# A change to a kernel

A Trainium2 kernel in Tile. Each change is traced through the code before it is run; then its result is given, and at the end why.

## The inputs

From the reference program:

~~~python
D_MODEL = 1024
BATCH = 1
SEQ = 256
DEPTH = 2
BRANCH_WIDTH = D_MODEL // 2
N_BRANCHES = 4
ATT_HEADS = 8
ATT_KV_HEADS = 2
ATT_HEAD_DIM = BRANCH_WIDTH // ATT_HEADS
ROT_DIM = ATT_HEAD_DIM // 4
ROPE_THETA = 500000.0
IDX_HEADS = 4
IDX_HEAD_DIM = 64
INDEX_TOPK = 256
Q_BLOCK = 128
RWKV_HEAD = 64
RWKV_HEADS = BRANCH_WIDTH // RWKV_HEAD
RWKV_DECAY_LORA = 32
RWKV_A_LORA = 32
RWKV_GATE_LORA = 96
RWKV_GN_EPS = 64e-5
POOL_WINDOWS = (2, 4, 8, 16)
POOL_GROUPS = len(POOL_WINDOWS)
POOL_GROUP_DIM = BRANCH_WIDTH // POOL_GROUPS
RET_HEADS = 8
RET_KEY_DIM = BRANCH_WIDTH // 2 // RET_HEADS
RET_VALUE_DIM = BRANCH_WIDTH // RET_HEADS
RET_CHUNK = 128
RET_THETA = 10000.0
RET_GN_EPS = 1e-6
D_FF = 4 * D_MODEL
NORM_EPS = 1e-5
A_COLS = (ATT_HEADS * ATT_HEAD_DIM, ATT_KV_HEADS * ATT_HEAD_DIM, ATT_KV_HEADS * ATT_HEAD_DIM,
          IDX_HEADS * IDX_HEAD_DIM, IDX_HEAD_DIM, IDX_HEADS)
C_COLS = (BRANCH_WIDTH,)
N_A = sum(A_COLS)
N_B = sum(B_COLS)
N_C = sum(C_COLS)
def setup_inputs(seed=0):
    out = dict(first_inputs(seed))
    for name, value in second_inputs(seed + 1).items():
        if name != "x":
            out[name + "_2"] = value
    return out
def setup_inputs(seed=0):
    import zlib
    import numpy as np
    out = dict(_drawn_inputs(seed))
    spreads = {}
    factors = {'rwkv_w2': 2.946,
     'rwkv_a0': 2.865,
     'rwkv_k_k': 2.706,
     'norm_mix_2': 6.007,
     'norm_ffn_2': 4.68,
     'gdn_a_log_2': 3.624,
     'gdn_o_norm_2': 8.0,
     'mla_q_norm_2': 8.0,
     'mla_kv_norm_2': 8.0,
     'final_norm_2': 2.958}
    for name, (base, spread) in spreads.items():
        noise = np.random.default_rng([zlib.crc32(name.encode()), seed]).standard_normal(out[name].shape)
        drawn = base * np.exp(spread * noise) if base else spread * noise
        out[name] = jnp.asarray(drawn.astype(out[name].dtype))
    for name, factor in factors.items():
        out[name] = (out[name] * factor).astype(out[name].dtype)
    return out
~~~

## The kernel

This version passes the check below. Parts that the changes do not touch are left out, as marked.

~~~python
import math
from contextlib import ExitStack
import numpy as np
import concourse.bacc as _bacc
import concourse.bass as bass
import concourse.tile as tile
from concourse import mybir
from concourse.bass_utils import run_bass_kernel_spmd
import concourse._compat as _compat
def _quiet(*args, **kwargs):
    pass
_compat.warn_once_per_call_stack = _quiet
# ... lines 13 to 17 left out
F = mybir.dt.float32
R = mybir.dt.float32r
# ... lines 20 to 24 left out
OP = mybir.AluOpType
AX = mybir.AxisListType
PSUM = bass.MemoryType.PSUM
P = 128
S = 256
# ... lines 30 to 37 left out
def chunks_t(w):
    k, n = w.shape
    return w.reshape(2, 4, P, n // 256, 256).transpose(3, 0, 2, 1, 4).reshape(-1, P, 4, 256)
# ... lines 41 to 52 left out
def constants():
    p = np.arange(P)
    h8 = np.arange(8)
    ident = np.eye(P)
# ... lines 57 to 97 left out
MODS = (([(0, 0, 32)], 5.0), ([(0, 32, 48), (1, 0, 8)], 6.6), ([(1, 8, 24)], 8.0), ([(1, 24, 48)], 4.0))
# ... lines 99 to 107 left out
PV2 = _lay([("nm", 8), ("nf", 8), ("mb", 48), ("gd", 2), ("cv", 48), ("on", 1), ("qn", 4), ("kn", 2)])
def pack(a):
# ... lines 110 to 117 left out
    qcols = np.concatenate([rng(A + h * 64, 64) for h in hp])
# ... lines 119 to 122 left out
    fc = np.concatenate(fc)
    tc_ = np.concatenate([qcols, rng(A + 512, 256), rng(A + 768, 256), rng(Dd, 1024)])
    o["wf"] = f(np.stack([chunks_f(w_in[l][:, fc]) for l in range(L)]))
    o["wt"] = f(np.stack([chunks_t(w_in[l][:, tc_]) for l in range(L)]))
    pvs, sms = [], []
    for l in range(L):
        mu = a["rwkv_mu"][l]
        m = lambda s, n: mu[s - B:s - B + n]
        mu1 = np.concatenate([m(gd0, 96), m(wd0, 32)])[:, None]
        mu2 = np.zeros((P, 1), np.float32)
        mu2[:32, 0] = m(ad0, 32)
        pvs.append(np.concatenate([
# ... lines 135 to 137 left out
            cols(a["ret_gn_g"][l]), cols(a["gate_b"][l].reshape(-1)), cols(a["mlp_norm_g"][l])], 1))
        sm = np.zeros((P, 1536), np.float32)
# ... lines 140 to 142 left out
        sm[:, 1024:] = a["pool_w"][l].transpose(1, 0, 2).reshape(P, 512)
        sms.append(sm)
    o["pv1"] = f(np.stack(pvs))
    o["sm1"] = f(np.stack(sms))
    wb = a["w_branch"].reshape(L, 4, W, D).copy()
    rows = np.concatenate([rng(h * 64, 64) for h in hp])
    wb[:, 0] = wb[:, 0][:, rows]
    o["wb"] = f(wb.reshape(L, 4, 4, P, 4, 2, P).transpose(0, 1, 4, 3, 5, 2, 6))
# ... lines 151 to 153 left out
    o["x"] = f(a["x"].reshape(S, D))
    o["pos"] = f(np.stack([a["positions"].reshape(S), a["positions_2"].reshape(S)]).astype(np.int32)
                 .reshape(2, 2, P).transpose(2, 0, 1))
    o["fin1"] = f(a["final_norm_g"].reshape(1, D))
    o["cst"], o["cst1"], o["msk"] = CARR, LARR, MARR
    o["c"] = f(a["c_2"].reshape(1, D))
    o["modw"] = f(a["mod_w_2"].reshape(L, D, 48, P).transpose(0, 2, 3, 1))
    hw = a["hy_w_in_2"][0]
    ba = np.zeros((D, P), np.float32)
    ba[:, 0:4] = hw[:, 2048:2052]
    ba[:, 32:36] = hw[:, 2052:2056]
    o["hyf"] = f(np.concatenate([chunks_f(ba), chunks_f(hw[:, :2048])], 0))
# ... lines 166 to 172 stand in the diff
    o["uqn"] = f(uq[:, :, :128].reshape(4, P, 4, 2, P).transpose(2, 1, 3, 0, 4))
    o["uqr"] = f(uq[:, :, 128:].reshape(4, P, 2, 256).transpose(2, 1, 0, 3))
    o["ukn"] = f(uk[:, :, :128].reshape(2, P, 2, 4, P).transpose(2, 1, 3, 0, 4))
    o["ukv"] = f(uk[:, :, 128:].reshape(2, P, 2, 512).transpose(2, 1, 0, 3))
    o["mlo"] = f(chunks_r(a["mla_w_out_2"][0]))
    o["wq"] = f(np.stack([chunks_f(a["peer_w_q_2"][l]) for l in range(L)]))
    o["sk"] = f(a["peer_sub_keys_2"].reshape(L, 2, 8, P, P).transpose(0, 1, 4, 2, 3))
    o["pu"] = f(a["peer_u_2"].reshape(L, P, P, 8, P).transpose(0, 1, 4, 3, 2))
    o["pw"] = f(a["peer_v_2"].reshape(L, P, P, D))
    o["fin2"] = f(cols(a["final_norm_2"]))
    pv = []
    for l in range(L):
# ... lines 185 to 189 left out
        d["cv"] = a["gdn_conv_2"][0].reshape(4, 12, P).transpose(2, 1, 0).reshape(P, 48)
        d["on"] = cols(a["gdn_o_norm_2"][0])
        d["qn"] = cols(a["mla_q_norm_2"][0])
        d["kn"] = cols(a["mla_kv_norm_2"][0])
        pv.append(np.concatenate([d[k] for k in PV2 if k != "_n"], 1))
    o["pv2"] = f(np.stack(pv))
    return o
class Plan:
    LAG = 0.3
    def __init__(s, tc):
# ... lines 200 to 203 left out
        s.last = 0.0
        s.floor = 0.0
        s.after = {}
# ... lines 207 to 211 left out
    def alloc(s, key, bufs, ap):
# ... lines 213 to 221 left out
        q.append(name)
# ... lines 223 to 239 left out
    def cost(s, eng, op, out, ins):
        n = max([out.free_size()] + [x.free_size() for x in ins])
        if eng == "PE":
            n = out.free_size()
            if op == "matmul" and ins[-1].dtype == R:
# ... lines 245 to 278 left out
        on = [x for x in aps if x.tensor.name in s.born]
# ... lines 280 to 293 left out
                s.seen.setdefault(x.tensor.name, {})[s.box(x)] = f + (0.0 if eng == "PE" else s.LAG)
        s.last = max(s.last, f + s.LAG)
# ... lines 296 to 317 left out
        s.tensor = Noted(plan, nc.tensor, "PE")
# ... lines 319 to 322 left out
class K:
    def __init__(s, ctx, tc, I, O, upto):
        s.ctx, s.tc, s.I, s.O, s.upto = ctx, tc, I, O, upto
        s.plan = Plan(tc)
# ... lines 327 to 333 left out
    def pool(s, name, bufs=1, space=None, ctx=None):
        kw = dict(space=space) if space is not None else {}
        return (ctx or s.ctx).enter_context(s.tc.tile_pool(name=name, bufs=bufs, **kw))
    def t(s, pool, shape, dt=F, tag="t", bufs=None):
        s.n += 1
        kw = dict(bufs=bufs) if bufs is not None else {}
        y = pool.tile(shape, dt, tag=tag, name=f"{tag}_{s.n}", **kw)
        s.plan.alloc((id(pool), tag), bufs or (4 if pool in (s.pmm, s.psm) else 1), y)
        return y
    def mm(s, shape=(P, 512)):
        return s.t(s.pmm, list(shape), F, "mm")
    def sm(s, shape=(P, 512)):
        return s.t(s.psm, list(shape), F, "sm")
    def load_w(s, src, shape):
        if s.pre:
            return s.pre.pop(0)
        nc = s.nc
        n = 1
        for k in shape:
            n *= k
        raw = s.t(s.ring, [P, 1024], F, "raw", bufs=s.RAW)[:, :n]
        hi = s.t(s.ring, [P, 1024], R, "hi", bufs=s.HI)[:, :n]
        lo = s.t(s.ring, [P, 1024], R, "lo", bufs=s.HI)[:, :n]
        nc.sync.dma_start(raw, src)
        nc.scalar.copy(hi, raw)
        s.count += 1
        eng = nc.gpsimd if s.count % 4 < s.POOL4 else nc.vector
        eng.tensor_tensor(lo, raw, hi.bitcast(F), op=OP.subtract)
        v = lambda x: x.rearrange("p (a b) -> p a b", b=shape[-1]) if len(shape) == 2 else \
            x.rearrange("p (a b c) -> p a b c", b=shape[1], c=shape[2])
        return v(hi), v(lo)
    def mm3(s, out, lh, ll, rh, rl, start, stop):
        m = s.nc.tensor.matmul
        m(out, lh, rh, start=start, stop=False)
        m(out, lh, rl, start=False, stop=False)
        m(out, ll, rh, start=False, stop=stop)
    def split(s, hi, lo, src, eng=None):
        s.nc.scalar.copy(hi, src)
        s.nc.vector.tensor_tensor(lo, src, hi.bitcast(F), op=OP.subtract)
    def rsqrt(s, out, v, tmp, wide=None):
        nc = s.nc
        nc.vector.tensor_scalar(out.bitcast(I32), v.bitcast(I32), -0.5, 1597463007.0, op0=OP.mult, op1=OP.add)
        for i in range(3):
            nc.vector.scalar_tensor_tensor(tmp, out, -0.5, out, op0=OP.mult, op1=OP.mult)
            nc.vector.tensor_tensor(tmp, tmp, v, op=OP.mult)
            if i == 2 and wide is not None:
                m = wide.shape[-1]
                w = lambda x: x.to_broadcast(list(x.shape[:-1]) + [m])
                nc.vector.scalar_tensor_tensor(wide, w(tmp), 1.5, w(out), op0=OP.add, op1=OP.mult)
            else:
                nc.vector.scalar_tensor_tensor(out, tmp, 1.5, out, op0=OP.add, op1=OP.mult)
    def setup(s):
        nc, I = s.nc, s.I
        s.RAW, s.HI = 3, 3
        s.count, s.POOL4 = 0, 0
        s.pst = s.pool("pst")
# ... lines 390 to 395 left out
        s.ss = [None, None]
# ... lines 397 to 403 left out
        s.ident = s.c["ident"]
# ... lines 405 to 407 left out
        nc, I = s.nc, s.I
# ... lines 409 to 444 left out
        nc, I = s.nc, s.I
# ... lines 446 to 459 left out
    def rstd(s, t, eps):
        nc = s.nc
        v, h, y, z = (s.t(s.pst, [P, 1], F, f"rs{i}", bufs=2) for i in range(4))
        ss = s.ss[t]
# ... lines 464 to 470 left out
    def norm_T(s, pool, eps, scale, bias=None, pre=()):
        nc = s.nc
        hi = s.t(s.pst, [P, 8, S], R, "hT", bufs=1)
        lo = s.t(s.pst, [P, 8, S], R, "lT", bufs=1)
        ps = [s.mm((P, 2, S)) for k2 in range(4)]
        for t in range(2):
            rs = s.rstd(t, eps)
# ... lines 478 to 505 left out
        nc, I = s.nc, s.I
# ... lines 507 to 516 left out
    def final(s, fw, eps, out=None):
        nc = s.nc
        for t in range(2):
            rs = s.rstd(t, eps)
# ... lines 521 to 536 left out
    MARGIN = 0.2
    def run(s, gen):
        for _ in gen:
            pass
    def weave(s, *gens):
        live = [[g, 0.0, None] for g in gens]
        while live:
            best = None
            for e in live:
                if e[2] is not None and not e[2]():
                    continue
                if e[1] <= s.plan.pe + 0.05:
                    best = e
                    break
                if best is None or e[1] < best[1]:
                    best = e
            s.plan.last, s.plan.dve, best[1], best[2] = 0.0, 0.0, 0.0, None
            try:
                r = next(best[0])
            except StopIteration:
                live.remove(best)
                continue
            if r is None:
                best[1] = s.plan.last + s.MARGIN
            elif callable(r):
                best[2] = r
            else:
                best[1] = r
# ... lines 565 to 568 left out
    def layer1(s, l):
        nc, I, b1 = s.nc, s.I, s.b1
        v = s.pvs(l)
        sm = s.t(b1, [P, 1536], F, "smw", bufs=1)
        s.h = s.norm_T(b1, 1e-5, v["an"], pre=[I["wf"][l][i] for i in range(2)])
        s.plan.floor = s.plan.pe + 6
        nc.sync.dma_start(sm, I["sm1"][l])
        s.plan.floor = 0.0
        s.wf, s.wt = I["wf"][l], I["wt"][l]
        s.run(s.lora(v, sm))
        if l == 0:
            s.plan.floor = s.plan.pe
# ... lines 581 to 587 left out
            s.l = {k: late[:, o:o + n] for k, (o, n) in LOFF.items()}
            s.plan.floor = 0.0
        s.mg = s.t(b1, [P, 8, S], F, "mg", bufs=1)
        o_b = s.o_pair()
        s.done = [None] * 4
        s.merged = 0
        s.gated = []
# ... lines 595 to 601 stand in the diff
            mh = s.t(b1, [P, 4, S], R, "o4", bufs=s.O4)
            ml = s.t(b1, [P, 4, S], R, "o4", bufs=s.O4)
            for k in range(0, 4, 2):
                m2 = s.mg[:, 4 * i + k:4 * i + k + 2, :]
                nc.scalar.mul(mh[:, k:k + 2, :], m2, 0.5)
                nc.vector.scalar_tensor_tensor(ml[:, k:k + 2, :], m2, 0.5, mh[:, k:k + 2, :].bitcast(F),
                                               op0=OP.mult, op1=OP.subtract)
# ... lines 609 to 611 left out
        s.weave(s.modulate(*MODS[l]), s.mlp(l, h))
    def others(s, v, sm):
        for n, f in enumerate((lambda o: s.poolb(v, sm, o), s.dsa, lambda o: s.ret(v, o))):
# ... lines 615 to 617 left out
            yield from f(o)
            s.done[n] = o
    def f_cols(s, i, n=2):
        ps = s.mm((P, n, S))
        for j in range(n):
            yield from s.hold()
            w = s.load_w(s.wf[i + j].rearrange("p a b -> p (a b)"), (8, P))
            yield from s.proj_f(ps[:, j, :], w, s.h)
            s.held = False
        return ps
    def t_cols(s, i):
        ps = [s.mm((P, 256)) for t in range(2)]
        for half in range(2):
            yield from s.hold()
            w = s.load_w(s.wt[2 * i + half].rearrange("p a b -> p (a b)"), (4, 256))
            for t in range(2):
                sl = slice(t * P, (t + 1) * P)
                for j in range(4):
                    k = 4 * half + j
                    s.mm3(ps[t], s.h[0][:, k, sl], s.h[1][:, k, sl], w[0][:, j, :], w[1][:, j, :], k == 0, k == 7)
                    if j % 2:
                        yield 0.0
            s.held = False
        return ps
    def acc4(s):
        return [[s.sm() for n in range(2)] for t in range(2)]
    def rows_step(s, acc, items, start, stop):
        last = len(items) - 1
        for t in range(2):
            q = slice(t * P, (t + 1) * P)
            for i, (ah, al, w) in enumerate(items):
                for n in range(2):
                    c = slice(n * 512, (n + 1) * 512)
                    s.mm3(acc[t][n], ah[:, q], al[:, q], w[0][:, c], w[1][:, c], start and i == 0, stop and i == last)
    def add_acc(s, acc, g=None, pool=None):
        nc = s.nc
        for t in range(2):
            for n in (1, 0) if g is not None else (0, 1):
                c = slice(n * 512, (n + 1) * 512)
# ... lines 657 to 659 left out
                elif n:
                    y = s.t(pool, [P, 512], F, "o2", bufs=s.O2) if pool else s.y_alloc()
# ... lines 662 to 668 left out
    def rows_out(s, items, g=None, pool=None):
        acc = s.acc4()
        n = len(items)
        for i in range(0, n, 2):
            ws = []
            for ah, al, src in items[i:i + 2]:
                w = s.load_w(src, (1, 1024))
                ws.append((ah, al, (w[0][:, 0, :], w[1][:, 0, :])))
            if i < n - 2:
                for j, x in enumerate(ws):
# ... lines 679 to 682 left out
    def mlp(s, l, h):
        nc, I, b1 = s.nc, s.I, s.b1
        acc = s.acc4()
        q = []
        def down():
            j, ah, al = q.pop(0)
            ws = []
            for i in range(2):
                w = s.load_w(I["dn"][l][2 * j + i], (1, 1024))
                ws.append((ah[:, i, :], al[:, i, :], (w[0][:, 0, :], w[1][:, 0, :])))
# ... lines 693 to 698 left out
        for j in range(16):
            ps = s.mm((P, 2, S))
            for i in range(2):
                w = s.load_w(I["up"][l][2 * j + i].rearrange("p a b -> p (a b)"), (8, P))
                yield from s.proj_f(ps[:, i, :], w, h)
            r = s.t(b1, [P, 2, S], F, "gate", bufs=s.GATE)
            ah = s.t(b1, [P, 2, S], R, "o2", bufs=s.O2)
            al = s.t(b1, [P, 2, S], R, "sq", bufs=s.SQ)
# ... lines 707 to 709 left out
            q.append((j, ah, al))
            if j >= 1:
                yield from down()
        while q:
            yield from down()
        s.add_acc(acc)
    def gates(s, v):
        nc = s.nc
        for n in range(4):
            if n >= 2 and s.merged < n - 1:
                yield lambda: s.merged >= n - 1
            br = MERGE[n]
# ... lines 722 to 728 stand in the diff
                g.append(gt)
                yield 0.0
            s.gated.append(g)
    def merges(s, l):
        nc, b1 = s.nc, s.b1
        for n in range(4):
            if s.done[n] is None or len(s.gated) <= n:
                yield lambda: s.done[n] is not None and len(s.gated) > n
            oh, ol = s.done[n]
            for i, gt in enumerate(s.gated[n]):
                ps = s.mm((P, 2, S))
                yield from s.hold()
                w = s.load_w(s.I["wb"][l][MERGE[n]][i].rearrange("p a b c -> p (a b c)"), (2, 4, P))
                for j in range(2):
                    for k in range(4):
                        s.mm3(ps[:, j, :], w[0][:, j, k, :], w[1][:, j, k, :], oh[:, k, :], ol[:, k, :], k == 0, k == 3)
                        if k % 2:
                            yield 0.0
                s.held = False
                m = s.mg[:, 2 * i:2 * i + 2, :]
                if n == 0:
                    nc.vector.scalar_tensor_tensor(m, gt, 1.0, ps, op0=OP.add, op1=OP.mult)
                else:
                    nc.vector.scalar_tensor_tensor(gt, gt, 1.0, ps, op0=OP.add, op1=OP.mult)
# ... lines 753 to 758 stand in the diff
        return s.t(s.pst, [P, 2 * D], F, "x", bufs=1)
    def get_x(s):
        s.x = s.t(s.pst, [P, 2, D], F, "x", bufs=1)
        s.nc.sync.dma_start(s.x, s.xd)
    def o_pair(s):
        return (s.t(s.b1, [P, 4, S], R, "oh", bufs=s.OB), s.t(s.b1, [P, 4, S], R, "ol", bufs=s.OB))
    MIXP = 0
    ACT4, GPACE, SELP = 2, 2.0, 1
    OB, O4, O2, RA, SQ, GATE, UM = 2, 5, 4, 14, 6, 4, 1
    def o4(s, shape):
        return s.t(s.b1, [P] + list(shape), F, "o4", bufs=s.O4)
    def o2(s, shape):
        return s.t(s.b1, [P] + list(shape), F, "o2", bufs=s.O2)
    def ra(s, shape=(S,)):
        return s.t(s.b1, [P] + list(shape), F, "ra", bufs=s.RA)
    def poolb(s, v, sm, o):
# ... lines 775 to 780 left out
        for i in range(2):
            ps = yield from s.f_cols(14 + 2 * i)
# ... lines 783 to 789 left out
        for g in range(4):
            sh = 1 << (g + 1)
            nc.vector.scalar_tensor_tensor(res[:, g, 16:], y[:, g, pad + 16:], 1.0 / sh, pc[:, g, pad + 16:],
                                           op0=OP.mult, op1=OP.subtract)
            tt(res[:, g, :16], y[:, g, pad:pad + 16], p16[:, g, :], op=OP.mult)
            tt(res[:, g, :16], res[:, g, :16], pc[:, g, pad:pad + 16], op=OP.subtract)
# ... lines 796 to 800 left out
        for i in range(2):
# ... lines 802 to 805 left out
            for j in range(2):
                g = 2 * i + j
                nc.scalar.activation(oh[:, g, :], ps[:, j, :], AF.Copy, scale=v["ps"][:, g:g + 1])
                nc.vector.scalar_tensor_tensor(ol[:, g, :], ps[:, j, :], v["ps"][:, g:g + 1], oh[:, g, :].bitcast(F),
                                               op0=OP.mult, op1=OP.subtract)
            yield
    def rope(s, pool, x, t, H, half, c0):
        tt = s.nc.gpsimd.tensor_tensor
        cos = s.cos[:, t, c0:c0 + half][:, None, :].to_broadcast([P, H, half])
        sin = s.sin[:, t, c0:c0 + half][:, None, :].to_broadcast([P, H, half])
        x1 = x[:, :, :half]
        x2 = x[:, :, half:2 * half]
        u = s.t(pool, [P, 2, H * half], F, "o2", bufs=s.O2)
        w = s.t(pool, [P, 2, H * half], F, "o2", bufs=s.O2)
        r = lambda a: a.rearrange("p (h d) -> p h d", h=H)
        tt(r(u[:, 0, :]), x1, cos, op=OP.mult)
        tt(r(u[:, 1, :]), x2, cos, op=OP.mult)
        tt(r(w[:, 0, :]), x2, sin, op=OP.mult)
        tt(r(w[:, 1, :]), x1, sin, op=OP.mult)
        tt(x1, r(u[:, 0, :]), r(w[:, 0, :]), op=OP.subtract)
        tt(x2, r(u[:, 1, :]), r(w[:, 1, :]), op=OP.add)
    def dsa(s, o):
        nc, b1 = s.nc, s.b1
# ... lines 829 to 833 left out
        for i in range(4):
            pst = yield from s.t_cols(i)
# ... lines 836 to 850 left out
        for k2 in range(4):
# ... lines 852 to 859 left out
        for t in range(2):
            nk = (t + 1) * P
            q = slice(t * P, (t + 1) * P)
            acc = None
            for e in range(2):
                ps = s.sm((P, 2, S))
                rows = slice(e * 64, e * 64 + 64)
# ... lines 867 to 888 left out
            for g in range(2):
                p = s.o4((4, S))
                rows = slice(g * 64, g * 64 + 64)
                per = 512 // nk
# ... lines 893 to 905 left out
    def attend1(s, p, H, t, vs, oh, ol, alloc):
        nc = s.nc
        pT = []
        for kt in range(t + 1):
            ps = s.sm((P, H, P))
            for b in range(H):
                nc.tensor.transpose(ps[:, b, :], p[:, b, kt * P:(kt + 1) * P], s.ident)
            y = alloc((H, P))
            nc.scalar.copy(y, ps)
            pT.append(y)
            yield
        ps = s.sm((P, H, P))
        for b in range(H):
            for kt in range(t + 1):
                nc.tensor.matmul(ps[:, b, :], vs(b, kt), pT[kt][:, b, :], start=kt == 0, stop=kt == t)
        nc.scalar.copy(oh, ps)
        nc.vector.tensor_tensor(ol, ps, oh.bitcast(F), op=OP.subtract)
        yield
# ... lines 924 to 926 left out
        for kt in range(t + 1):
# ... lines 928 to 934 left out
        ps = s.sm((P, H, P))
        for kt in range(t + 1):
# ... lines 937 to 939 left out
        nc.vector.tensor_tensor(ol, ps[rows], oh.bitcast(F), op=OP.subtract)
        yield
    def softmax(s, pool, p, H, nk, scale=1.0):
        nc = s.nc
        mx = s.t(pool, [P, 8], F, "mx", bufs=2)
        sm = s.t(pool, [P, 8], F, "sx", bufs=2)
        nc.vector.tensor_reduce(mx[:, :H], p[:, :, :nk], axis=AX.X, op=OP.max)
        nc.vector.tensor_scalar(mx[:, :H], mx[:, :H], -scale, None, op0=OP.mult)
        for b in range(H):
            nc.scalar.activation(p[:, b, :nk], p[:, b, :nk], AF.Exp, bias=mx[:, b:b + 1], scale=scale,
                                 accum_out=sm[:, b:b + 1])
        nc.vector.reciprocal(sm[:, :H], sm[:, :H])
        for b in range(H):
            nc.vector.tensor_scalar(p[:, b, :nk], p[:, b, :nk], sm[:, b:b + 1], None, op0=OP.mult)
    def ret(s, v, o_out):
        nc, b1 = s.nc, s.b1
# ... lines 956 to 959 left out
        for i in range(4):
            pst = yield from s.t_cols(4 + i)
# ... lines 962 to 971 left out
        for k2 in range(2):
# ... lines 973 to 984 left out
        ps = s.sm((P, 2, 64))
# ... lines 986 to 995 left out
        for e in range(4):
            rows = slice(e * 32, e * 32 + 32)
# ... lines 998 to 1010 left out
        for i in range(2):
            ps = s.sm((P, 2, S))
            for j in range(2):
                for e in range(2):
                    h = 2 * (i + 2 * j) + e
                    for c in range(2):
# ... lines 1017 to 1019 left out
                        if c == 1:
                            rows = slice((h % 4) * 32, (h % 4) * 32 + 32)
# ... lines 1022 to 1042 left out
        ps = s.sm((P, n, S))
        for j in range(n):
            nc.tensor.matmul(ps[:, j, :], s.c["bd64"], y[:, j, :], start=True, stop=True)
        nc.vector.tensor_tensor(y, y, ps, op=OP.subtract)
# ... lines 1047 to 1049 left out
        ps = yield from s.head_rsqrt(pool, sq, 1 / 64.0, eps)
        nc.vector.tensor_tensor(y, y, ps, op=OP.mult)
    def head_rsqrt(s, pool, sq, scale, eps, floor=None):
        nc = s.nc
        n = sq.shape[1]
        ps = s.sm((P, 2, n, 2))
# ... lines 1056 to 1058 left out
        v, rs, tm = (s.t(pool, [P, 4 * n, 1], F, f"h{i}", bufs=2) for i in range(3))
        ps = ps.rearrange("p t n e -> p (t n e)")[:, :, None]
# ... lines 1061 to 1068 left out
        ps = s.sm((P, n, S))
# ... lines 1070 to 1075 left out
        nc, b1 = s.nc, s.b1
# ... lines 1077 to 1082 left out
        ps = yield from s.f_cols(0)
# ... lines 1084 to 1086 left out
        ps = s.sm((P, 2, P))
# ... lines 1088 to 1104 left out
    def rwkv_block(s, B, v, sm, o):
        nc, b1 = s.nc, s.b1
# ... lines 1107 to 1117 left out
        ps = yield from s.f_cols(i0)
        nc.scalar.copy(raw[:, 0:2, 1:], ps)
        ps = yield from s.f_cols(i0 + 2, 1)
# ... lines 1121 to 1131 left out
        ps = s.sm((P, S))
        nc.tensor.matmul(ps, sm[96:, B * P:(B + 1) * P], d1[96:, :], start=True, stop=True, tile_position=(96, 0))
        ACT(sg, ps, AF.Tanh, bias=vc("w0"), scale=0.5)
        TS(sg, sg, 0.5, 0.5, op0=OP.mult, op1=OP.add)
        ps = s.sm((P, S))
        nc.tensor.matmul(ps, sm[:32, 512 + B * P:512 + (B + 1) * P], d2, start=True, stop=True)
        ACT(a, ps, AF.Tanh, bias=vc("a0"), scale=0.5)
# ... lines 1139 to 1144 left out
        ps = yield from s.head_rsqrt(b1, sq, 1.0, 0.0, floor=1e-24)
# ... lines 1146 to 1152 left out
        ch = lambda z: z.rearrange("p (c t) -> p c t", c=2)
# ... lines 1154 to 1164 left out
        ACT(e3, x, AF.Exp, scale=-KAPPA)
        ACT(e2, x, AF.Exp, scale=KAPPA)
        ACT(e1, xm, AF.Exp, scale=-KAPPA)
        ACT(m1s, m1s, AF.Exp, scale=-KAPPA)
# ... lines 1169 to 1182 left out
        ps = s.sm((P, S))
        nc.tensor.matmul(ps, s.c["bd64"], rk[:, 0, :], start=True, stop=True)
        bonus = ra()
        STT(bonus, ps, 64.0, vv, op0=OP.mult, op1=OP.mult)
# ... lines 1187 to 1199 left out
        for u in range(4):
            c, e = divmod(u, 2)
            cc = slice(c * P, (c + 1) * P)
            rows = slice(e * 64, e * 64 + 64)
# ... lines 1204 to 1215 left out
        for c in range(2):
            cc = slice(c * P, (c + 1) * P)
            rhs = s.t(b1, [P, 2, 64], F, "rhs", bufs=4)
            for e in range(2):
                rows = slice(e * 64, e * 64 + 64)
# ... lines 1221 to 1232 left out
            if c == 0:
                ps = s.sm((P, 64))
                for e in range(2):
                    rows = slice(e * 64, e * 64 + 64)
# ... lines 1237 to 1242 left out
            for e in range(2):
                rows = slice(e * 64, e * 64 + 64)
                nc.tensor.matmul(ps[rows], Vt[:, c, rows], um[:, 2 * c + e, 3, :], start=True, stop=False)
                nc.tensor.matmul(ps[rows], U[:, e, :], um[:, 2 * c + e, 1, :], start=False, stop=c == 0)
                if c == 1:
                    nc.tensor.matmul(ps[rows], m1[rows, :], kr[rows, c, 1, :], start=False, stop=True)
            nc.scalar.copy(yt[:, 0, cc], ps)
            yield
        yield from s.head_norm(b1, yt, 64e-5, ra)
        yield 0.0
        ps = s.sm((P, S))
# ... lines 1254 to 1257 left out
        TT(y, y, ps, op=OP.mult)
        s.split(oh[:, B, :], ol[:, B, :], y)
        yield
    def tri_inverse(s, pool, nLT, box):
        nc = s.nc
        n = nLT.shape[1]
        idb = s.ident[:, None, :].to_broadcast([P, n, P])
# ... lines 1265 to 1268 left out
        for lev in range(7):
# ... lines 1270 to 1276 left out
            for u in range(n):
                if lev == 0:
                    nc.tensor.transpose(ps[:, u, :], nLT[:, u, :], s.ident)
# ... lines 1280 to 1298 left out
            yield s.plan.ready(x)
        yield s.plan.ready(xt)
        box.append(xt)
    def block2(s):
        nc, I = s.nc, s.I
        s.O4 = 3
        for l in range(2):
            with ExitStack() as ctx:
                s.b1 = b = s.pool(f"mix{l}", ctx=ctx)
                sc, sh, g = s.mod_cols(b, l, 0)
                s.h = s.norm_T(b, 1e-6, sc, sh, pre=[I["mlt"][0], I["mlt"][1]] if l else [I["hyf"][0]])
                o = (s.t(b, [P, 8, S], R, "ohh", bufs=1), s.t(b, [P, 8, S], R, "oll", bufs=1))
                if l == 0:
                    s.hybrid(o)
# ... lines 1313 to 1319 stand in the diff
            if s.upto == f"b2l{l}_mix":
                return
            with ExitStack() as ctx:
                s.peer(s.pool(f"peer{l}", ctx=ctx), l)
            if s.upto == f"b2l{l}":
# ... lines 1325 to 1330 stand in the diff
        sg = s.t(s.b1, [P, D], F, "o4", bufs=s.O4)
# ... lines 1332 to 1339 stand in the diff
                nc.sync.dma_start(raw, s.I["modw"][l][j])
                nc.vector.scalar_tensor_tensor(raw, raw, 1.0, s.cond, op0=OP.mult, op1=OP.mult,
                                               accum_out=s.mod[l][:, j:j + 1])
                yield s.plan.pe + pace
            nc.vector.tensor_tensor(s.mod[l][:, a:b], s.mod[l][:, a:b], s.pv2[l]["mb"][:, a:b], op=OP.add)
    def mod_cols(s, pool, l, half):
# ... lines 1346 to 1350 left out
    def row_of(s, row, col):
        nc = s.nc
        for i in range(2):
            ps = s.mm((P, 4, P))
            for j in range(4):
                c = col[:, 4 * i + j:4 * i + j + 1]
                nc.tensor.matmul(ps[:, j, :], c.to_broadcast([P, P]), s.ident, start=True, stop=True)
            nc.scalar.copy(row[:, i * 512:(i + 1) * 512], ps.rearrange("p j c -> p (j c)"))
        return row
    def hybrid(s, o):
        s.wf, s.wt = s.I["hyf"], s.I["hyt"]
        s.condition()
        s.weave(s.gdn(o), s.moba(o), s.modulate(*MODS[2]))
    def gdn(s, o):
        nc, b1 = s.nc, s.b1
# ... lines 1366 to 1371 left out
        ps = yield from s.f_cols(0, 1)
        ps = ps[:, 0, :]
# ... lines 1374 to 1376 left out
        r4 = slice(32, 36)
        ACT(bg[0:4], ps[0:4], AF.Tanh, scale=0.5)
# ... lines 1379 to 1381 left out
        ACT(ab[r4], ab[r4], AF.Exp, scale=-1.0)
# ... lines 1383 to 1396 left out
        for c in range(4):
            cc = slice(c * 64, (c + 1) * 64)
# ... lines 1399 to 1423 left out
        ps = s.sm((P, 2, 4))
# ... lines 1425 to 1429 left out
        def unit(x, n, scale, eps):
            ps = s.sm((P, 2, n))
            for b in range(n):
                sq = t1("sil1", (S,), 2)
                ACT(sq, x[:, b, :], AF.Square)
                for t in range(2):
                    nc.tensor.matmul(ps[:, t, b:b + 1], sq[:, t * P:(t + 1) * P], s.ones, start=True, stop=True)
                yield 0.0
            vv, rs, tm = (s.t(b1, [P, 2, 8], F, k)[:, :, :n] for k in ("g8v", "g8r", "g8t"))
            TS(vv, ps, scale, eps, op0=OP.mult, op1=OP.add)
            s.rsqrt(rs, vv, tm)
            yield
            return rs
# ... lines 1443 to 1447 left out
        rs = yield from unit(y, 8, 0.25, 1e-6)
# ... lines 1449 to 1453 left out
        of = t1("of", (4, S), 1)
        for hp in range(2):
# ... lines 1456 to 1459 left out
            for hh in range(2):
# ... lines 1461 to 1468 left out
                ch = lambda z: z.rearrange("p (c t) -> p c t", c=2)
# ... lines 1470 to 1541 left out
        rs = yield from unit(of, 4, 1 / 128.0, 1e-6)
        on = t1("onh", (1,), 1)
        TS(on, v["on"], 0.5, None, op0=OP.mult)
        for h in range(0, 4, 2):
            ps = s.sm((P, 2, S))
            spread(ps, rs, h)
# ... lines 1548 to 1552 left out
    def moba(s, o):
        nc, b1 = s.nc, s.b1
        qkv = [s.t(b1, [P, 2, 4, P], F, f"mq{i}") for i in range(3)]
        for i in range(6):
            pst = yield from s.t_cols(i)
            for t, ps in enumerate(pst):
# ... lines 1559 to 1561 left out
        for i in range(2):
            y = s.t(b1, [P, 4, S], F, f"mT{i}")
            for t in range(2):
                s.rope(b1, qkv[i][:, t], t, 4, 64, 24)
            yield
            for k2 in range(2):
                ps = s.sm((P, 2, S))
                for j in range(2):
                    for t in range(2):
                        nc.tensor.transpose(ps[:, j, t * P:(t + 1) * P], qkv[i][:, t, 2 * k2 + j, :], s.ident)
                nc.scalar.copy(y[:, 2 * k2:2 * k2 + 2, :], ps)
                yield
            T.append(y)
        qT, kT = T
        for t in range(2):
            nk = (t + 1) * P
            p = s.t(b1, [P, 4, S], F, "mp", bufs=1)
            per = 512 // nk
            for b0 in range(0, 4, per):
                ps = s.sm((P, per, nk))
                for b in range(per):
                    nc.tensor.matmul(ps[:, b, :], qT[:, b0 + b, t * P:(t + 1) * P], kT[:, b0 + b, :nk],
                                     start=True, stop=True)
                s.causal(p[:, b0:b0 + per, :nk], ps, nk, 128.0 ** -0.5)
            yield
            s.softmax(b1, p, 4, nk)
            yield
            q = slice(t * P, (t + 1) * P)
            yield from s.attend1(p, 4, t, lambda b, kt: qkv[2][:, kt, b, :], o[0][:, 4:8, q], o[1][:, 4:8, q], s.o2)
    def causal(s, p, ps, nk, scale):
        nc = s.nc
        n = p.shape[1]
        if nk > P:
            nc.scalar.mul(p[:, :, :nk - P], ps[:, :, :nk - P], scale)
        nc.vector.scalar_tensor_tensor(p[:, :, nk - P:], ps[:, :, nk - P:], scale,
                                       s.c["cbd"][:, None, :].to_broadcast([P, n, P]), op0=OP.mult, op1=OP.add)
    def mla(s, o):
# ... lines 1599 to 1610 stand in the diff
            ps = s.mm((P, 64))
            sl = slice(t * P, (t + 1) * P)
            for k in range(8):
                s.mm3(ps, s.h[0][:, k, sl], s.h[1][:, k, sl], w[0][:, k, :], w[1][:, k, :], k == 0, k == 7)
# ... lines 1615 to 1662 stand in the diff
                ps = s.mm((P, 2, S))
                for jj in range(2):
                    j = 2 * j2 + jj
                    for k in range(2):
# ... lines 1667 to 1673 stand in the diff
                ps = s.mm((P, 256))
                sl = slice(t * P, (t + 1) * P)
# ... lines 1676 to 1694 stand in the diff
                sl = slice(t * P, (t + 1) * P)
# ... lines 1696 to 1722 stand in the diff
        TS = nc.vector.tensor_scalar
        ACT = nc.scalar.activation
        sc, sh, g = s.mod_cols(pool, l, 1)
        av = s.t(pool, [P, P // 2, S, 2], F, "act")
        flat = av.rearrange("p a t j -> p (a t j)")
        ptr = [P * S]
        def arena(shape, dt=F):
# ... lines 1730 to 1741 left out
        s.b1 = pool
# ... lines 1743 to 1752 left out
        def pace():
            return s.plan.pe + PACE * s.plan.dve
        def select():
# ... lines 1756 to 1758 left out
            for b in range(0, 16, 2):
                ps = yield from s.f_cols(b)
# ... lines 1761 to 1763 left out
            for hf in range(2):
                sk = s.t(s.ring, [P, 1024], F, "raw", bufs=s.RAW)
                nc.sync.dma_start(sk, I["sk"][l][hf].rearrange("p a b -> p (a b)"))
                for t in range(2):
                    for b0 in range(0, 8, 4):
                        ps = s.sm((P, 4, P))
                        for b in range(4):
                            k = b0 + b
                            nc.tensor.matmul(ps[:, b, :], qT[:, hf * 8 + k, t * P:(t + 1) * P],
                                             sk[:, k * P:(k + 1) * P], start=True, stop=True)
                        nc.scalar.copy(sc_[:, t, hf * 8 + b0:hf * 8 + b0 + 4, :], ps)
# ... lines 1775 to 1863 left out
        def gates(half, bank):
            h64 = half * 64
            row = lambda n, m, o=0: iota[:, None, o:o + m].to_broadcast([P, n, m])
            col = lambda x, m: x[:, :, None].to_broadcast([P, x.shape[1], m])
            yield lambda: s.upped >= h64 + 64
            NB = 8
            for n in range(S // NB):
# ... lines 1871 to 1880 left out
                for m in range(NB // 4):
                    o2 = s.t(pool, [P, 4, P], B16, "o2", bufs=3)
# ... lines 1883 to 1939 left out
def body(tc, I, O, upto="all"):
# ... lines 1941 to 1951 left out
    I = {}
    for n, a in shapes.items():
        I[n] = nc.dram_tensor(n, a.shape, mybir.dt.from_np(a.dtype), kind="ExternalInput").ap()
# ... lines 1955 to 1966 left out
~~~

## The check

Each version is built for the chip and then run in the instruction-level simulator with its race detector on. The run must end, and the outputs must be finite and agree with the reference within bounds. A version can fail by a data race, a semaphore race, a deadlock, NaN or inf, wrong values, a read of memory that it has not written, or a refusal by the build. The simulator fills memory that was never written with NaN and refuses most reads of bytes that still belong to an earlier tile. Tile gives a tile its slot at its first write; tiles of one tag take their slots in the order in which the code first writes them, while other ready work may be reordered; a deadlock over slots is found when the kernel is built. The race detector takes semaphore waits and drains, with what follows from them, as order. Queue order serves between TensorE's matmuls and transposes, except in the row-tile case below; on another engine it does not order a compute instruction's write after an earlier compute instruction's read, whatever the distance. It also counts as data races, when nothing orders them, two engines on one PSUM bank and 32-partition quadrant, reads included; two matmuls from different row tiles of one tiling mode into one bank and quadrant; and two Pool instructions in which different Q7 cores both read or both write the same 16 partitions, the cores being counted from each operand's start partition. A wait on an engine's compute instruction covers its earlier compute instructions. Most reads of SBUF or PSUM bytes last written under another tensor's name are refused, padding included.

## Change 1, to the kernel above

~~~diff
--- before.py
+++ after.py
@@ -166,7 +166,7 @@
     o["hyt"] = f(chunks_t(hw[:, 2056:]))
     o["hyo"] = f(chunks_r(a["hy_w_out_2"][0]))
     mw = a["mla_w_in_2"][0]
-    o["mlt"] = f(chunks_t(mw[:, :768]))
+    o["mlt"] = f(chunks_t(np.concatenate([mw[:, 512:768], mw[:, :512]], 1)))
     o["mlk"] = f(mw[:, 768:].reshape(8, P, 64).transpose(1, 0, 2))
     uq = a["mla_w_uq_2"][0].reshape(512, 8, 192)
     uk = a["mla_w_ukv_2"][0].reshape(256, 8, 256)
@@ -595,7 +595,6 @@
         s.room = s.put_x().rearrange("p (i j t) -> p i j t", i=4, j=2)
         s.POOL4 = s.MIXP
         s.weave(s.rwkv(v, sm, o_b), s.others(v, sm), s.merges(l), s.gates(v))
-        s.get_x()
         s.POOL4 = 0
         items = []
         for i in range(2):
@@ -722,7 +721,7 @@
             g = []
             for i in range(4):
                 ps = yield from s.f_cols(22 + n * 8 + 2 * i)
-                gt = s.room[:, i] if n % 2 else s.t(s.b1, [P, 2, S], F, "gate", bufs=s.GATE)
+                gt = s.room[:, i] if n % 2 == 0 else s.t(s.b1, [P, 2, S], F, "gate", bufs=s.GATE)
                 for j in range(2):
                     b = br * 8 + 2 * i + j
                     nc.scalar.activation(gt[:, j, :], ps[:, j, :], AF.Tanh, bias=v["gb"][:, b:b + 1], scale=0.5)
@@ -753,6 +752,8 @@
                     nc.gpsimd.tensor_tensor(m, m, gt, op=OP.add)
                 yield 0.0
             s.merged = n + 1
+            if n == 2:
+                s.get_x()
     def put_x(s):
         s.nc.sync.dma_start(s.xd, s.x)
         s.x = None
@@ -1313,7 +1314,9 @@
                     src = I["hyo"]
                 else:
                     s.condition()
-                    s.weave(s.mla(o), s.modulate(*MODS[3]))
+                    s.latent = None
+                    s.weave(*[s.mla_heads(o, t, g) for g in range(2) for t in range(2)], s.mla(o),
+                            s.modulate(*MODS[3]))
                     src = I["mlo"]
                 gr = s.row_of(s.t(b, [P, D], F, "o4", bufs=s.O4), g)
                 s.rows_out([(o[0][:, k, :], o[1][:, k, :], src[k]) for k in range(8)], gr, b)
@@ -1325,6 +1328,7 @@
                 return
     def condition(s):
         nc = s.nc
+        floor, s.plan.floor = s.plan.floor, max(s.plan.floor, s.plan.pe + 6)
         s.cond = s.t(s.b1, [P, D], F, "cond")
         src = s.I["c"]
         nc.sync.dma_start(s.cond, bass.AP(tensor=src.tensor, offset=src.offset, ap=[[0, P], [1, D]]))
@@ -1332,8 +1336,10 @@
         nc.scalar.activation(sg, s.cond, AF.Tanh, scale=0.5)
         nc.vector.tensor_scalar(sg, sg, 0.5, 0.5, op0=OP.mult, op1=OP.add)
         nc.vector.tensor_tensor(s.cond, s.cond, sg, op=OP.mult)
+        s.plan.floor = floor
     def modulate(s, parts, pace):
         nc = s.nc
+        yield s.plan.pe + 10
         for l, a, b in parts:
             for j in range(a, b):
                 raw = s.t(s.b1, [P, D], F, "o4", bufs=s.O4)
@@ -1599,12 +1605,36 @@
         nc, I, b1 = s.nc, s.I, s.b1
         v = s.pv2[1]
         s.wt = I["mlt"]
+        def unit(x, n):
+            ss = s.t(b1, [P, 2], F, "ss", bufs=2)
+            tmp = s.t(b1, [P, 2], F, "rt", bufs=2)
+            rs = s.t(b1, [P, 2], F, "rs", bufs=2)
+            for t in range(2):
+                junk = s.t(b1, [P, 512], F, "o2", bufs=s.O2)
+                nc.scalar.activation(junk[:, :n * P], x[:, t, :], AF.Square, accum_out=ss[:, t:t + 1])
+            nc.vector.tensor_scalar(ss, ss, 1.0 / (n * P), 1e-6, op0=OP.mult, op1=OP.add)
+            s.rsqrt(rs, ss, tmp)
+            for t in range(2):
+                nc.vector.tensor_scalar(x[:, t, :], x[:, t, :], rs[:, t:t + 1], None, op0=OP.mult)
+        def over(hi, lo, x, col, k2):
+            ps = s.sm((P, 2, S))
+            for j in range(2):
+                for t in range(2):
+                    k = 2 * k2 + j
+                    nc.tensor.transpose(ps[:, j, t * P:(t + 1) * P], x[:, t, k * P:(k + 1) * P], s.ident)
+            for j in range(2):
+                k = 2 * k2 + j
+                c = v[col][:, k:k + 1]
+                nc.scalar.activation(hi[:, k, :], ps[:, j, :], AF.Copy, scale=c)
+                nc.vector.scalar_tensor_tensor(lo[:, k, :], ps[:, j, :], c, hi[:, k, :].bitcast(F),
+                                               op0=OP.mult, op1=OP.subtract)
         cq = s.t(b1, [P, 2, 512], F, "cq")
         ck = s.t(b1, [P, 2, 256], F, "ck")
-        for i in range(3):
-            pst = yield from s.t_cols(i)
-            for t, ps in enumerate(pst):
-                nc.scalar.copy(cq[:, t, i * 256:(i + 1) * 256] if i < 2 else ck[:, t, :], ps)
+        pst = yield from s.t_cols(0)
+        for t, ps in enumerate(pst):
+            nc.scalar.copy(ck[:, t, :], ps)
+        unit(ck, 2)
+        kready = s.plan.last + s.MARGIN
         kr = s.t(b1, [P, 2, 2, 64], F, "kr")
         w = s.load_w(I["mlk"].rearrange("p a b -> p (a b)"), (8, 64))
         for t in range(2):
@@ -1615,48 +1645,26 @@
             nc.scalar.copy(kr[:, t, 0, :], ps)
             s.rope(b1, kr[:, t, 0:1, :], t, 1, 32, 88)
             nc.gpsimd.tensor_copy(kr[:, t, 1, :], kr[:, t, 0, :])
+        for i in range(2):
+            pst = yield from s.t_cols(1 + i)
+            for t, ps in enumerate(pst):
+                nc.scalar.copy(cq[:, t, i * 256:(i + 1) * 256], ps)
+        unit(cq, 4)
+        qready = s.plan.last + s.MARGIN
+        yield kready
+        kh, kl = (s.t(b1, [P, 2, S], R, n) for n in ("chk", "clk"))
+        over(kh, kl, ck, "kn", 0)
+        krT = s.t(b1, [P, S], F, "krT")
         ps = s.sm((P, S))
         for t in range(2):
             nc.tensor.transpose(ps[:, t * P:(t + 1) * P], kr[:, t].rearrange("p a b -> p (a b)"), s.ident)
-        krT = s.t(b1, [P, S], F, "krT")
         nc.scalar.copy(krT, ps)
-        cT = []
-        for name, x, n, col in (("q", cq, 4, "qn"), ("k", ck, 2, "kn")):
-            ss = s.t(b1, [P, 2], F, "ss", bufs=2)
-            tmp = s.t(b1, [P, 2], F, "rt", bufs=2)
-            rs = s.t(b1, [P, 2], F, "rs", bufs=2)
-            for t in range(2):
-                junk = s.t(b1, [P, 512], F, "o2", bufs=s.O2)
-                nc.scalar.activation(junk[:, :n * P], x[:, t, :], AF.Square, accum_out=ss[:, t:t + 1])
-            nc.vector.tensor_scalar(ss, ss, 1.0 / (n * P), 1e-6, op0=OP.mult, op1=OP.add)
-            s.rsqrt(rs, ss, tmp)
-            for t in range(2):
-                nc.vector.tensor_scalar(x[:, t, :], x[:, t, :], rs[:, t:t + 1], None, op0=OP.mult)
-            hi = s.t(b1, [P, n, S], R, f"ch{name}")
-            lo = s.t(b1, [P, n, S], R, f"cl{name}")
-            for k2 in range(n // 2):
-                ps = s.sm((P, 2, S))
-                for j in range(2):
-                    for t in range(2):
-                        k = 2 * k2 + j
-                        nc.tensor.transpose(ps[:, j, t * P:(t + 1) * P], x[:, t, k * P:(k + 1) * P], s.ident)
-                for j in range(2):
-                    k = 2 * k2 + j
-                    c = v[col][:, k:k + 1]
-                    nc.scalar.activation(hi[:, k, :], ps[:, j, :], AF.Copy, scale=c)
-                    nc.vector.scalar_tensor_tensor(lo[:, k, :], ps[:, j, :], c, hi[:, k, :].bitcast(F),
-                                                   op0=OP.mult, op1=OP.subtract)
-            cT.append((hi, lo))
-        (qh, ql), (kh, kl) = cT
-        qn = s.t(b1, [P, 8, S], F, "qnT")
+        qh, ql = (s.t(b1, [P, 4, S], R, n) for n in ("chq", "clq"))
+        yield qready
+        for k2 in range(2):
+            over(qh, ql, cq, "qn", k2)
+        yield 0.0
         kn = s.t(b1, [P, 8, S], F, "knT")
-        for i in range(4):
-            w = s.load_w(I["uqn"][i].rearrange("p a b c -> p (a b c)"), (2, 4, P))
-            ps = s.mm((P, 2, S))
-            for j in range(2):
-                for k in range(4):
-                    s.mm3(ps[:, j, :], w[0][:, j, k, :], w[1][:, j, k, :], qh[:, k, :], ql[:, k, :], k == 0, k == 3)
-            nc.scalar.copy(qn[:, 2 * i:2 * i + 2, :], ps)
         for i in range(2):
             w = s.load_w(I["ukn"][i].rearrange("p a b c -> p (a b c)"), (4, 2, P))
             for j2 in range(2):
@@ -1667,7 +1675,11 @@
                         s.mm3(ps[:, jj, :], w[0][:, j, k, :], w[1][:, j, k, :], kh[:, k, :], kl[:, k, :],
                               k == 0, k == 1)
                 nc.scalar.copy(kn[:, 4 * i + 2 * j2:4 * i + 2 * j2 + 2, :], ps)
+                yield 0.0
         qr = s.t(b1, [P, 2, 8, 64], F, "qr")
+        qrT = s.t(b1, [P, 4, S], F, "qrT")
+        qn = s.t(b1, [P, 8, S], F, "qnT")
+        val = s.t(b1, [P, 2, 8, P], F, "val")
         for i in range(2):
             w = s.load_w(I["uqr"][i].rearrange("p a b -> p (a b)"), (4, 256))
             for t in range(2):
@@ -1676,19 +1688,19 @@
                 for k in range(4):
                     s.mm3(ps, qh[:, k, sl], ql[:, k, sl], w[0][:, k, :], w[1][:, k, :], k == 0, k == 3)
                 nc.scalar.copy(qr[:, t, 4 * i:4 * i + 4, :].rearrange("p h d -> p (h d)"), ps)
-        for t in range(2):
-            s.rope(b1, qr[:, t], t, 8, 32, 88)
-        qrT = s.t(b1, [P, 4, S], F, "qrT")
-        for k2 in range(2):
-            ps = s.sm((P, 2, S))
-            for j in range(2):
-                for t in range(2):
-                    k = 2 * k2 + j
-                    nc.tensor.transpose(ps[:, j, t * P:(t + 1) * P],
-                                        qr[:, t, 2 * k:2 * k + 2, :].rearrange("p h d -> p (h d)"), s.ident)
-            nc.scalar.copy(qrT[:, 2 * k2:2 * k2 + 2, :], ps)
-        val = s.t(b1, [P, 2, 8, P], F, "val")
+                s.rope(b1, qr[:, t, 4 * i:4 * i + 4, :], t, 4, 32, 88)
+                yield 0.0
+        rready = s.plan.last + s.MARGIN
         for i in range(2):
+            for i2 in range(2 * i, 2 * i + 2):
+                w = s.load_w(I["uqn"][i2].rearrange("p a b c -> p (a b c)"), (2, 4, P))
+                ps = s.mm((P, 2, S))
+                for j in range(2):
+                    for k in range(4):
+                        s.mm3(ps[:, j, :], w[0][:, j, k, :], w[1][:, j, k, :], qh[:, k, :], ql[:, k, :],
+                              k == 0, k == 3)
+                nc.scalar.copy(qn[:, 2 * i2:2 * i2 + 2, :], ps)
+                yield 0.0
             w = s.load_w(I["ukv"][i].rearrange("p a b -> p (a b)"), (2, 512))
             for t in range(2):
                 ps = s.mm()
@@ -1696,27 +1708,39 @@
                 for k in range(2):
                     s.mm3(ps, kh[:, k, sl], kl[:, k, sl], w[0][:, k, :], w[1][:, k, :], k == 0, k == 1)
                 nc.scalar.copy(val[:, t, 4 * i:4 * i + 4, :].rearrange("p h d -> p (h d)"), ps)
-        scale = 192.0 ** -0.5
-        def heads(t, e):
-            nk = (t + 1) * P
-            q = slice(t * P, (t + 1) * P)
-            p = s.t(b1, [P, 4, S], F, "mp", bufs=2)
-            per = 512 // nk
-            rows = slice(e * 64, e * 64 + 64)
-            for b0 in range(0, 4, per):
-                ps = s.sm((P, per, nk))
-                for b in range(per):
-                    h = 2 * (b0 + b) + e
-                    nc.tensor.matmul(ps[:, b, :], qn[:, h, q], kn[:, h, :nk], start=True, stop=False)
-                    nc.tensor.matmul(ps[:, b, :], qrT[rows, h // 2, q], krT[rows, :nk], start=False, stop=True)
-                s.causal(p[:, b0:b0 + per, :nk], ps, nk, scale)
-            yield
-            s.softmax(b1, p, 4, nk)
-            yield
-            yield from s.attend1(p, 4, t, lambda b, kt: val[:, kt, 2 * b + e, :], o[0][:, e:e + 7:2, q],
-                                 o[1][:, e:e + 7:2, q], s.o2)
-        s.weave(heads(0, 0), heads(0, 1))
-        s.weave(heads(1, 0), heads(1, 1))
+                yield 0.0
+            if i == 0:
+                yield rready
+            ps = s.sm((P, 2, S))
+            for j in range(2):
+                for t in range(2):
+                    k = 2 * i + j
+                    nc.tensor.transpose(ps[:, j, t * P:(t + 1) * P],
+                                        qr[:, t, 2 * k:2 * k + 2, :].rearrange("p h d -> p (h d)"), s.ident)
+            nc.scalar.copy(qrT[:, 2 * i:2 * i + 2, :], ps)
+            s.latent = qn, qrT, kn, krT, val, i + 1
+            yield 0.0
+    def mla_heads(s, o, t, g):
+        nc, b1 = s.nc, s.b1
+        yield lambda: s.latent and s.latent[5] > g
+        qn, qrT, kn, krT, val, _ = s.latent
+        nk = (t + 1) * P
+        q = slice(t * P, (t + 1) * P)
+        p = s.t(b1, [P, 4, S], F, "mp", bufs=4)
+        per = 512 // nk
+        for b0 in range(0, 4, per):
+            ps = s.sm((P, per, nk))
+            for b in range(per):
+                h = 4 * g + b0 + b
+                rows = slice(h % 2 * 64, h % 2 * 64 + 64)
+                nc.tensor.matmul(ps[:, b, :], qn[:, h, q], kn[:, h, :nk], start=True, stop=False)
+                nc.tensor.matmul(ps[:, b, :], qrT[rows, h // 2, q], krT[rows, :nk], start=False, stop=True)
+            s.causal(p[:, b0:b0 + per, :nk], ps, nk, 192.0 ** -0.5)
+            yield 0.0
+        s.softmax(b1, p, 4, nk)
+        yield
+        h = slice(4 * g, 4 * g + 4)
+        yield from s.attend1(p, 4, t, lambda b, kt: val[:, kt, 4 * g + b, :], o[0][:, h, q], o[1][:, h, q], s.o2)
     def peer(s, pool, l):
         nc, I = s.nc, s.I
         TT = nc.vector.tensor_tensor
~~~

### Trace

1. Hunks in order.
- H1: the `mlt` columns are reordered to k-latent (512:768) first, then q-latent (0:512).
- H2: `s.get_x()` is removed after the `layer1` weave (tag "x", bufs=1, DRAM `xd`).
- H3: gates use `s.room` for even `n` and tag "gate" (GATE=4) for odd `n`.
- H4: `s.get_x()` is called inside `merges` after `n == 2`.
- H5: four `mla_heads` generators are woven with `mla` and `modulate`; adds `s.latent`.
- H6: `condition` sets and restores `plan.floor`; `modulate` gains a leading yield.
- H7: `mla` is reordered, with helpers `unit` and `over` and a per-`i` rope with H=4; tags "sm", "mm", "o2".
- H8: `mla_heads` takes heads `4g..4g+3`, `rows` by `h % 2`, "mp" bufs 4, PSUM tag "sm".

2. H1. Does the order match the reads? `chunks_t` with n=768 gives index `2*i + half` for 256-column group i. Group 0 is `mw[:, 512:768]`, and `t_cols(0)` goes to `ck`. Groups 1 and 2 are `mw[:, 0:512]`, and `t_cols(1 + i)` goes to `cq[:, t, i*256:(i+1)*256]`. The prefetch `pre=[I["mlt"][0], I["mlt"][1]]` is popped by the first two `load_w` calls. The heads are blocked at the start and `modulate` does not call `load_w`, so these are the two halves of `t_cols(0)`. The `mlk` load comes third. Consistent.

3. H2 to H4. Is the "x" slot free when `get_x` writes it? `room` is the single "x" slot with four slices. Gates n=0 and n=2 use `room[:, 0..3]`; n=2 is traced only after `merged >= 1`, so merge 0 has read them. Gates n=1 and n=3 use four "gate" slots; n=3 follows `merged >= 2`, so merge 1 has read them. The last access to `room` is `tensor_tensor(m, m, gt, op=OP.add)` in merge 2, and `get_x` is traced after it. Can the DMA block the sync queue against merge 2? Merge 2's weight loads were traced earlier, and its gates were complete (`len(s.gated) > n`), so nothing it needs sits behind the DMA. `xd` is written by `put_x` before the weave. Whether `ret` or `rwkv` touch `s.x` is left out; it was None there before.

4. H6. Both edits change planned times only; `floor` is restored. No buffer is touched.

5. H5 and H7, the weave. `best` could be None only if every live generator is blocked. `mla` yields numbers only and raises `latent[5]` to 2 before it ends, so all four heads unblock. `s.latent` is None at first, so the lambda is falsy without indexing.

6. H7, writers before readers. For g=0, released at `latent[5] = 1`: `kn` is complete (both i), `qn[:, 0:4]` comes from i2=0,1, `val[:, t, 0:4]` from i=0, and `qrT[:, 0:2]` from k=0,1. Heads 0 to 3 read `qrT[:, h // 2]` = 0,0,1,1. For g=1, heads 4 to 7 read `qn[:, 4:8]`, `qrT[:, 2:4]` and `val[:, kt, 4:8]`, all written in trip i=1. `rope` on `qr[:, t, 4i:4i+4, :]` with H=4, half=32 uses `u` of [P, 2, 128] and covers the same elements as before. `krT` is copied after both `kr` halves are written. Every read has a prior writer under the same name.

7. H7, weight ring with HI=3. `load_w` in `mla` now has yields between load and use, without `hold`. No other woven generator calls `load_w`, so each `hi`/`lo` pair is consumed before the next load of the same generator. No slot is taken early.

8. Slot pressure on "sm" (4) and "o2" (4). Each `sm` tile in `mla_heads` and `attend1` is written and read before the yield. `pT` tiles live across yields: t=0 holds one, t=1 holds two. The passing code peaked at two t=1 generators, four tiles. Now four generators can hold 1+2+1+2 = 6 against O2=4. g=1 is released a full trip after g=0; whether their `attend1` phases overlap depends on `Plan` timing, which is left out. A fifth tile's copy waits for a PV matmul traced later, whose `sm` slot could in turn be held by transposes awaiting copies. A slot deadlock is possible, not shown. The ropes finish in trace order before any head starts.

9. H8, which rows of the array does each matmul use? The new lines:
`rows = slice(h % 2 * 64, h % 2 * 64 + 64)`
`matmul(ps[:, b, :], qn[:, h, q], kn[:, h, :nk], start=True, stop=False)`
`matmul(ps[:, b, :], qrT[rows, h // 2, q], krT[rows, :nk], start=False, stop=True)`
The Trainium skill, "TensorE: Matmul & The Clock Gate", states that the row position of the tile comes from the start partition of the operands. The rope matmul has K=64, so even heads use the row tile at 0 and odd heads the row tile at 64.

10. First trip, t=0, g=0: nk=128, per=4, `ps` is [128, 4, 128] fp32 = 2048 bytes, one bank. b=0: h=0, rows 0:64, bytes 0 to 511. b=1: h=1, rows 64:128, bytes 512 to 1023. b=2: rows 0:64. b=3: rows 64:128. Middle trip, t=1, g=0: nk=256, per=2, [128, 2, 256] = 2048 bytes; b0=0 holds h=0 and 1, b0=2 holds h=2 and 3. Last trip, t=1, g=1, b0=2: h=6 and 7. Every tile mixes both row tiles, and each output spans all 128 partitions, so all four quadrants are shared. The old `heads(t, e)` fixed `rows` by `e` for the whole tile, one row tile per bank.

11. Does anything order the two row tiles? The Trainium skill, "PSUM — Partial Sum Buffer", states that different row tiles cannot access one bank at the same time and that software has to synchronise them. Between the b=0 and b=1 rope matmuls stands the full K=128 matmul of h=1, on the same queue. The check accepts queue order between TensorE instructions except across row tiles, so that matmul is no wait. Tile gives two TensorE instructions queue order only, and the slices `ps[:, 0, :]` and `ps[:, 1, :]` carry no data dependency. Operand waits on `qn`, `qrT` and `krT` are on ScalarE copies traced before the b=0 matmul, so they do not follow from its completion. The reader `causal` comes after all b. Both matmuls are 64-row tiles, one tiling mode, into one bank and quadrant: the case the check counts as a data race.

12. Accumulation and space. Each group closes before the next `start=True`, so cleared bits harm no open sum. `o[:, 4g:4g+4, q]` matches `val` head `4g + b`. "mp" grows from 2 to 4 slots of 4096 bytes, 8 KiB per partition; the pool total cannot be formed from the printed lines.

13. Weighing. The row-tile conflict of steps 10 and 11 arises on every schedule, at the first `mla_heads` score tile. The "o2" deadlock of step 8 and the 8 KiB growth would stop the build earlier, but both are only possible. The forecast is a data race on a PSUM "sm" bank between the rope matmuls of heads 0 and 1.

Verdict before the run: it fails with a data race (chance of passing: 17 in 100).

### Result

The version failed with a data race.

~~~text
PsumBankConflict: PSUM bank conflict (core 0): PE WRITE(sm_4454_26911) and the earlier PE WRITE(sm_4454_26911) both use PSUM bank 5, partitions 0-31, and nothing orders them: the earlier instruction is PE instruction #17600 and engine PE is only synchronized with PE instructions through #17598. PSUM collision: two Tensor Engine matmuls from different row tiles (stationary operands at SBUF partitions 0 and 64, tiling mode 64x128) write the same PSUM bank quadrant (partitions 0-127 and 0-127) without ordering. The PE array runs different row tiles of one tiling mode concurrently; on trn2 this is NRT error 1004 (PSUM_COLLISION) at 4 or more fp32 columns per matmul and silently wrong sums at 1-2 columns.
Prior Instruction I-26913 :  PE Matmult wait:S[Activation_49]>=1902 out=[dt.float32@sm_4454_26911_set:[[512, 128], [1, 128]]] in=[dt.float32@krT_4400_26620_set:[[256, 64], [1, 128]], dt.float32@qrT_4418_26715_set:[[1024, 64], [1, 128]]] start_tensor_calc=False stop_tensor_calc=True tile_size=(64, 128) tile_position=(0, 0) 
Current Instruction I-26915 :  PE Matmult out=[dt.float32@sm_4454_26911_set+128:[[512, 128], [1, 128]]] in=[dt.float32@krT_4400_26620_set+16384:[[256, 64], [1, 128]], dt.float32@qrT_4418_26715_set+65536:[[1024, 64], [1, 128]]] start_tensor_calc=False stop_tensor_calc=True tile_size=(64, 128) tile_position=(64, 0) 
~~~

## Trying a fix

Step 11 found this. Instructions I-26913 and I-26915 are the rope matmuls of heads 0 and 1, at SBUF partitions 0 and 64, both writing `sm_4454` in bank 5. PE is synchronized only through #17598, before #17600. Each score tile needs heads of one parity.

~~~diff
--- before.py
+++ after.py
@@ -1728,13 +1728,12 @@
         q = slice(t * P, (t + 1) * P)
         p = s.t(b1, [P, 4, S], F, "mp", bufs=4)
-        per = 512 // nk
-        for b0 in range(0, 4, per):
-            ps = s.sm((P, per, nk))
-            for b in range(per):
-                h = 4 * g + b0 + b
-                rows = slice(h % 2 * 64, h % 2 * 64 + 64)
+        for e in range(2):
+            ps = s.sm((P, 2, nk))
+            rows = slice(e * 64, e * 64 + 64)
+            for b in range(2):
+                h = 4 * g + 2 * b + e
                 nc.tensor.matmul(ps[:, b, :], qn[:, h, q], kn[:, h, :nk], start=True, stop=False)
                 nc.tensor.matmul(ps[:, b, :], qrT[rows, h // 2, q], krT[rows, :nk], start=False, stop=True)
-            s.causal(p[:, b0:b0 + per, :nk], ps, nk, 192.0 ** -0.5)
+            s.causal(p[:, e:e + 3:2, :nk], ps, nk, 192.0 ** -0.5)
             yield 0.0
         s.softmax(b1, p, 4, nk)
~~~

Each "sm" tile now holds two heads of one parity, so one row tile writes its bank; a reused slot waits for `causal`. The strided destination puts head `4g + 2b + e` at index `2b + e`, leaving softmax, values and outputs aligned. At t=0 each generator takes two score tiles instead of one, which shifts the weave. The "o2" demand of up to six against four did not stop the earlier build, but remains the main risk. Chance of passing: 83 in 100.

The patched version passed the check.

The run confirms that the patched version builds and passes with one row tile per score tile; it was not run on a chip. The patch cures the fault by putting the two row tiles in separate PSUM tiles, and adds no explicit wait. It gives up the single four-head bank at t=0: each t=0 generator now fills two half-used "sm" tiles, with one more `causal` call and one more yield. All four generators stay woven.

## Why change 1 failed

The rule that decides the case is the check's own: queue order serves between TensorE instructions except across row tiles, and two row tiles of one tiling mode may not write one bank and quadrant unordered. Before the change, `rows = slice(e * 64, e * 64 + 64)` in `heads(t, e)` was fixed for the whole tile.

The Trainium skill, "PSUM — Partial Sum Buffer", gives error 1004 for such writes at 4 or more fp32 columns per matmul.

The trace in hindsight. Steps 10 and 11 decided it, and both hold. Step 5 ("`mla` yields numbers only") rested on left-out lines, since `t_cols` yields from `s.hold()`; steps 4 and 8 rested on the left-out `Plan`. The failing version was built and ran, so neither the "o2" deadlock of step 8 nor the 8 KiB growth of step 12 stopped it. The patched version keeps the four generators and "mp" with `bufs=4`, and passed too.

To carry over. When heads or blocks are regrouped into a shared PSUM tile, list the operand start partition of every matmul with K below 128 that writes that tile. Where two row tiles of one tiling mode would write one bank and quadrant, give them separate PSUM tiles, choose a layout that fixes the rows for the tile, or order the two matmuls by a wait; queue order alone does not serve.
